# A change to a kernel

A Trainium2 kernel in Tile. Each change is traced through the code before it is run; then its result is given, and at the end why.

## The inputs

From the reference program:

~~~python
D_MODEL = 1024
BATCH = 1
SEQ = 1024
DEPTH = 1
D_CONV = D_MODEL // 2
D_POOL = D_MODEL // 2
D_SC = D_MODEL // 2
CONV_A_K = 31
SC_K = 3
POOL_WINDOWS = (2, 4, 8, 16)
N_POOL_GROUPS = len(POOL_WINDOWS)
POOL_GROUP_DIM = D_POOL // N_POOL_GROUPS
POOL_OUT_DIM = D_MODEL // N_POOL_GROUPS
MAX_WINDOW = max(POOL_WINDOWS)
N_BRANCH = 3
PROJ_SPLITS = (D_CONV, 2 * D_CONV, 2 * D_CONV + D_POOL, 2 * D_CONV + D_POOL + D_SC,
               2 * D_CONV + D_POOL + 2 * D_SC, 2 * D_CONV + D_POOL + 3 * D_SC)
D_IN_PROJ = 2 * D_CONV + D_POOL + 3 * D_SC + N_BRANCH * D_MODEL
N_MEM = 256
XATTN_HEADS = 4
XATTN_HEAD_DIM = D_MODEL // XATTN_HEADS
MOE_GROUPS = 4
EXPERTS_PER_GROUP = 4
N_EXPERTS = MOE_GROUPS * EXPERTS_PER_GROUP
EXPERT_TOP_K = 2
D_EXPERT = D_MODEL // 4
EPS = 1e-6
kernel_name = "hybrid_gated_conv_pool_shortconv_hiermoe"
~~~

The reference program's inputs, by name, type and shape:

~~~text
x: float32 [1, 1024, 1024]
mem: float32 [1, 256, 1024]
norm_mix_g: float32 [1, 1024]
w_in: float32 [1, 1024, 6144]
conv_a_w: float32 [1, 31, 512]
conv_a_b: float32 [1, 512]
ln_a_g: float32 [1, 512]
ln_a_b: float32 [1, 512]
w_a_out: float32 [1, 512, 1024]
w_pool_grp: float32 [1, 4, 128, 256]
pool_scale: float32 [1, 1024]
conv_c_w: float32 [1, 3, 512]
w_c_out: float32 [1, 512, 1024]
w_o: float32 [1, 1024, 1024]
norm_x_g: float32 [1, 1024]
norm_mem_g: float32 [1, 1024]
w_xq: float32 [1, 1024, 1024]
w_xkv: float32 [1, 1024, 2048]
w_xo: float32 [1, 1024, 1024]
norm_ffn_g: float32 [1, 1024]
w_rg: float32 [1, 1024, 4]
b_rg: float32 [1, 4]
w_re: float32 [1, 1024, 16]
b_re: float32 [1, 16]
w_e_gate: float32 [1, 16, 1024, 256]
w_e_up: float32 [1, 16, 1024, 256]
w_e_down: float32 [1, 16, 256, 1024]
norm_f_g: float32 [1024]
~~~

## The kernel

This version passes the check below. Parts that the changes do not touch are left out, as marked.

~~~python
from contextlib import ExitStack
import concourse.bass as bass
import concourse.tile as tile
from concourse import mybir
from concourse.bass import ds
from concourse.masks import make_identity
from concourse._compat import with_exitstack
F32 = mybir.dt.float32
F32R = mybir.dt.float32r
BF16 = mybir.dt.bfloat16
I32 = mybir.dt.int32
AF = mybir.ActivationFunctionType
OP = mybir.AluOpType
# ... lines 14 to 16 left out
P = 128
H = P // 2
D = 1024
S = 1024
KD = D // P
NT = S // P
NMEM = 256
NH = 4
NE = 16
# ... lines 26 to 28 left out
EPS = 1e-6
BIG = 1e30
NBLK = S // P
ORDER = [0, 4, 8, 12, 1, 5, 9, 13, 2, 6, 10, 14, 3, 7, 11, 15]
NF = 13
NB_MORE = NF * (NBLK - 2) + (NE - NF) * NBLK
# ... lines 35 to 41 left out
class Split:
    def __init__(self, hi, lo):
        self.hi = hi
        self.lo = lo
    def __getitem__(self, i):
        return Split(self.hi[i], self.lo[i])
def mm3(nc, outs, lhs, rhs, first, last):
    for o, r in zip(outs, rhs):
        nc.tensor.matmul(o, lhsT=lhs.hi, rhs=r.hi, start=first, stop=False)
    for o, r in zip(outs, rhs):
        nc.tensor.matmul(o, lhsT=lhs.hi, rhs=r.lo, start=False, stop=False)
    for o, r in zip(outs, rhs):
        nc.tensor.matmul(o, lhsT=lhs.lo, rhs=r.hi, start=False, stop=last)
class Stream:
# ... lines 56 to 67 left out
    def load_to(self, n):
        n = min(n, len(self.items))
        while self.n_dma < n:
            i = self.n_dma
            src = self.items[i][0]
# ... lines 73 to 76 left out
            r = r[:, :src.shape[1]]
            self.queue.dma_start(r, src)
            self.raw[i] = r
            self.n_dma += 1
    def split_to(self, n):
# ... lines 82 to 84 left out
        while self.n_split < n:
            i = self.n_split
            pool, th, tl, nb = self.rings_of(i)
            hi = pool.tile([P, D], F32R, tag=th, bufs=nb, name=f"wh{i}")
            lo = pool.tile([P, D], F32R, tag=tl, bufs=nb, name=f"wl{i}")
            raw = self.raw.pop(i)
            w = raw.shape[1]
            hi = hi[:, :w]
            lo = lo[:, :w]
            g = self.items[i][1]
            if g is None:
                e_hi, e_lo = self.units_of(i)
                if e_hi is nc.scalar:
                    e_hi.copy(hi, raw)
                else:
                    e_hi.tensor_copy(hi, raw)
                e_lo.tensor_tensor(lo, raw, hi.bitcast(F32), op=OP.subtract)
            else:
                nc.scalar.activation(hi, raw, AF.Copy, scale=g)
                nc.vector.scalar_tensor_tensor(lo, raw, g, hi.bitcast(F32), op0=OP.mult, op1=OP.subtract)
            self.got[i] = Split(hi, lo)
# ... lines 106 to 110 left out
def kernel_body(ctx: ExitStack, tc: tile.TileContext, x, mem, rows, cols, w_in, w_ac,
# ... lines 112 to 114 left out
    pe, act, dve, pool_e = nc.tensor, nc.scalar, nc.vector, nc.gpsimd
    dram = ctx.enter_context(tc.tile_pool(name="dram", bufs=1, space=DRAM))
    kv_d = dram.tile([4, P, D], F32, name="kv_d")
    x1_d = dram.tile([S, D], F32, name="x1_d")
    t_d = dram.tile([S + P, D], F32, name="t_d")
    x2_d = dram.tile([S + P, D], F32, name="x2_d")
# ... lines 121 to 126 left out
    small = ctx.enter_context(tc.tile_pool(name="small", bufs=2))
# ... lines 128 to 137 left out
    ident2 = colt[:, 0:H]
# ... lines 139 to 141 left out
    def rstd_of(ss, name, n=1, y=None, base=EPS):
        pool = small if y is None else mo
        v = pool.tile([P, NT], F32, tag="v", bufs=2, name=f"v_{name}")[:, :n]
        if y is None:
            y = pool.tile([P, NT], F32, tag="y", bufs=2, name=f"y_{name}")[:, :n]
        pool_e.tensor_scalar(v, ss, 1.0 / D, base, op0=OP.mult, op1=OP.add)
        pool_e.tensor_tensor(y, v, minus_half[:, :n], op=OP.pow)
        return y
    def sumsq(src, junk, name):
        ss = small.tile([P, 1], F32, tag="ss", name=f"ss_{name}")
        act.activation(junk, src, AF.Square, accum_out=ss)
        return ss
    def transposes(src, name, n=8):
        ps = acc_tile(f"tr_{name}")
        for k in range(n):
            pe.transpose(ps[:, k * P:(k + 1) * P], src[:, k * P:(k + 1) * P], ident)
        return ps
    def split_into(dst, src):
        act.copy(dst.hi, src)
        dve.tensor_tensor(dst.lo, src, dst.hi.bitcast(F32), op=OP.subtract)
# ... lines 162 to 167 left out
    hT = Split(hpool.tile([P, KD, S], F32R, name="hTh"), hpool.tile([P, KD, S], F32R, name="hTl"))
# ... lines 169 to 174 left out
    def load_rows(key, src, queue):
        t = pp.tile([P, D], F32, tag="xr", bufs=5, name=f"xr_{key}")
        xr[key] = t
        queue.dma_start(t, src)
# ... lines 179 to 186 left out
    st.units_of = lambda i: (act, pool_e if i in (0, 7, 9, 11, 13, 15) else dve)
    make_identity(nc, ident)
    dve.memset(onesm, 1.0 / 512)
    dve.memset(epst, EPS)
    pool_e.memset(minus_half, -0.5)
# ... lines 192 to 200 left out
    def prep_square(key, b, i, n):
        if i == 0:
            sums[b] = small.tile([P, n], F32, tag="ssb", name=f"ssb{b}")
        act.activation(junk, xr[key], AF.Square, accum_out=sums[b][:, i:i + 1])
    def prep_rstd(b, n):
        rstds[b] = rstd_of(sums[b], b, n)
# ... lines 207 to 219 left out
    for h in range(2):
        src = {4 * h + k: mps[h][:, k * NMEM:(k + 1) * NMEM] for k in range(4)}
        for k in src:
            act.activation(memT.hi[:, k, :], src[k], AF.Copy, scale=col("gm", k))
        if h == 0:
            st.split_to(1)
        for k in src:
            dve.scalar_tensor_tensor(memT.lo[:, k, :], src[k], col("gm", k), memT.hi[:, k, :].bitcast(F32),
                                     op0=OP.mult, op1=OP.subtract)
# ... lines 229 to 234 left out
    nc.sync.dma_start(g_mix, rows[0:1, :].to_broadcast([P, D]))
# ... lines 236 to 241 left out
        ps = sm.tile([P, 512], F32, tag="sm", name="rbm_ps")
# ... lines 243 to 296 left out
    for c in range(16):
# ... lines 298 to 304 left out
        if c == 0:
            for k in range(KD):
                pe.matmul(o, lhsT=w.hi[:, k * P:(k + 1) * P], rhs=memT.hi[:, k, :], start=k == 0, stop=False)
                pe.matmul(o, lhsT=w.hi[:, k * P:(k + 1) * P], rhs=memT.lo[:, k, :], start=False, stop=False)
            for k in range(KD):
                pe.matmul(o, lhsT=w.lo[:, k * P:(k + 1) * P], rhs=memT.hi[:, k, :], start=False, stop=k == KD - 1)
# ... lines 311 to 320 left out
        if c % 4 == 3:
            ev = pp.tile([P, D], F32, tag="ev", bufs=2, name=f"kvev{c}")
            dve.tensor_tensor(ev.rearrange("p (c m) -> p c m", c=4), ps.rearrange("p (c m) -> p c m", c=4),
                              rbm[:, None, :].to_broadcast([P, 4, NMEM]), op=OP.mult)
# ... lines 325 to 339 left out
    pool_e.memset(zeros, 0.0)
    fillers = []
    def fill(n):
        for _ in range(n):
            if fillers:
                fillers.pop(0)()
    conv = [ap_.tile([P, S], F32, name=f"conv{i}") for i in range(4)]
    def queue_conv(i, glu):
        def tap0():
            dve.tensor_scalar(conv[i], glu[:, 0:S], col("conv_w", i * TAPS), col("conv_b", i),
                              op0=OP.mult, op1=OP.add)
        fillers.append(tap0)
        for k in range(1, TAPS):
            fillers.append(lambda k=k: dve.scalar_tensor_tensor(
                conv[i], glu[:, k:k + S], col("conv_w", i * TAPS + k), conv[i], op0=OP.mult, op1=OP.add))
# ... lines 355 to 377 left out
    def stage_a(i):
        proj(("in", T_AG + i), ev_sig(("a", i)), 5)
        def ev(ps):
            glu = ap_.tile([P, PADA + S], F32, tag="glu", bufs=2, name=f"glu{i}")
            pool_e.memset(glu[:, 0:PADA], 0.0)
            dve.tensor_tensor(glu[:, PADA:PADA + S], ps, sig.pop(("a", i)), op=OP.mult)
            queue_conv(i, glu)
        proj(("in", T_AV + i), ev, 5)
    def stage_p(g):
        w = 2 << g
        bh = mp.tile([P, S], F32R, tag="bh", bufs=4, name=f"ph{g}")
        bl = mp.tile([P, S], F32R, tag="bl", bufs=4, name=f"pl{g}")
        pooled = Split(bh, bl)
        def ev_u(ps):
            u = tmp_tile(f"u{g}", D + PADP)
            pool_e.memset(u[:, 0:PADP], 0.0)
            act.copy(u[:, PADP:], ps)
            s = u
            lo = 0
            sh = 1
            while sh < w:
                nx = tmp_tile(f"s{g}_{sh}", D + PADP)
                dve.tensor_tensor(nx[:, lo + sh:], s[:, lo + sh:], s[:, lo:D + PADP - sh], op=OP.add)
                lo += sh
# ... lines 402 to 404 left out
            dve.scalar_tensor_tensor(r, s[:, PADP:], 1.0 / w, u[:, PADP:], op0=OP.mult, op1=OP.subtract)
            c0 = CW["cinv"] + g * 16
            dve.tensor_tensor(r[:, 0:16], s[:, PADP:PADP + 16], colt[:, c0:c0 + 16], op=OP.mult)
            dve.tensor_tensor(r[:, 0:16], r[:, 0:16], u[:, PADP:PADP + 16], op=OP.subtract)
# ... lines 409 to 424 left out
    def stage_c1(i):
        loc = {}
        def ev_x(ps):
            t = tmp_tile(f"cx{i}")
            act.copy(t, ps)
            loc["x"] = t
        def ev_c(ps):
            p = tmp_tile(f"cp{i}", 2 + S)
            pool_e.memset(p[:, 0:2], 0.0)
            dve.tensor_tensor(p[:, 2:2 + S], ps, loc["x"], op=OP.mult)
            c = tmp_tile(f"cc{i}")
            dve.tensor_scalar(c, p[:, 0:S], col("conv_c", 3 * i), None, op0=OP.mult)
            for k in (1, 2):
                dve.scalar_tensor_tensor(c, p[:, k:k + S], col("conv_c", 3 * i + k), c, op0=OP.mult, op1=OP.add)
            loc["c"] = c
        def ev_b(ps):
            c = loc["c"]
            dve.tensor_tensor(c, ps, c, op=OP.mult)
            b = Split(mp.tile([P, S], F32R, tag="bh", bufs=4, name=f"cbh{i}"),
                      mp.tile([P, S], F32R, tag="bl", bufs=4, name=f"cbl{i}"))
# ... lines 445 to 449 left out
    def stage_out(br, tg, j, bvec):
        proj(("in", tg + j), ev_sig((br, j)), 4)
        def mm():
            w = mst.get(W_ITEM[("out", br, j // 2)])
            ps = acc_tile(f"pso{br}_{j}")
# ... lines 455 to 458 left out
        def mm_halves():
            w = mst.get(W_ITEM[("out", br, j // 2)])
            pss = []
            for c0 in (0, 512):
                ps = sm.tile([P, 512], F32, tag="sm", name=f"pso{br}_{j}_{c0}")
# ... lines 464 to 468 left out
        def ev_halves(pss):
            s = k8(sig.pop((br, j)))
            for h, ps in enumerate(pss):
# ... lines 472 to 474 left out
                (pool_e if h else dve).tensor_tensor(mg, mg, sh, op=OP.add)
# ... lines 476 to 478 left out
        def ev(ps):
            s = sig.pop((br, j))
            dve.tensor_tensor(s, ps, s, op=OP.mult)
            dve.tensor_tensor(chan_of(j), chan_of(j), k8(s), op=OP.add)
        steps.append((W_ITEM[("out", br, j // 2)], mm, ev, 1))
    sbr = []
    def ln_queue():
        loc = {}
        def sum4(dst, srcs):
            dve.tensor_tensor(dst, srcs[0], srcs[1], op=OP.add)
            return [lambda s=s: dve.tensor_tensor(dst, dst, s, op=OP.add) for s in srcs[2:]]
        def f_sum():
            loc["t"] = tmp_tile("lnsum")
            dve.tensor_tensor(loc["t"], conv[0], conv[1], op=OP.add)
        def f_add(i):
            dve.tensor_tensor(loc["t"], loc["t"], conv[i], op=OP.add)
# ... lines 495 to 498 left out
        def f_cen(i, h):
            sl = conv[i][:, h * 512:(h + 1) * 512]
            dve.tensor_tensor(sl, sl, loc["mean", h], op=OP.subtract)
        def f_sq(i):
            q = tmp_tile(f"lnsq{i}")
            act.activation(q, conv[i], AF.Square)
            if i == 0:
                loc["t"] = q
            else:
                dve.tensor_tensor(loc["t"], loc["t"], q, op=OP.add)
# ... lines 509 to 515 left out
        def f_newton(h):
# ... lines 517 to 521 left out
            for _ in range(2):
                dve.scalar_tensor_tensor(q, var, EPS, y, op0=OP.add, op1=OP.mult)
                dve.tensor_tensor(q, q, y, op=OP.mult)
                dve.tensor_scalar(q, q, -0.5, 1.5, op0=OP.mult, op1=OP.add)
# ... lines 526 to 561 left out
    def split_s():
        fill(len(fillers))
        for i in range(4):
            b = Split(mp.tile([P, S], F32R, tag="bh", bufs=4, name=f"sh{i}"),
                      mp.tile([P, S], F32R, tag="bl", bufs=4, name=f"sl{i}"))
# ... lines 567 to 571 left out
    for n, (wi, mm, ev, nf) in enumerate(steps):
# ... lines 573 to 582 left out
        if n == 2:
            for dst in (t_d, x2_d, out):
                nc.sync.dma_start(dst[S:S + P, :], zeros)
# ... lines 586 to 588 left out
        ps = mm()
# ... lines 590 to 592 left out
    rp = ctx.enter_context(tc.tile_pool(name="rp", bufs=1, reuse_waits="tile"))
# ... lines 594 to 596 left out
    atp = att.enter_context(tc.tile_pool(name="atp", bufs=1, reuse_waits="tile"))
    pool_e.memset(atp.tile([P, 64], F32, name="shift"), 0.0)
# ... lines 599 to 616 left out
    def raw_of_ring(i):
# ... lines 618 to 620 left out
        return (ringp, "raw2", 4) if q < 7 else (mo, "raw3", N_RAW3)
    ast.raws_of = raws_of
    def units_of(i):
        if i in (EW + 4, EW + 5, EW + 7):
            return act, pool_e
# ... lines 626 to 655 left out
    cnti = rp.tile([P, NE + 4], I32, name="cnti")
    cntf = rp.tile([P, NE + 4], F32, name="cntf")
    res = {}
    def res_load(g, src):
        t = atp.tile([P, D], F32, tag="res", bufs=3, name=f"res{g}")
        nc.sync.dma_start(t, src[(g % NT) * P:(g % NT + 1) * P, :])
        res[g] = t
    def routing_loads():
        nc.sync.dma_start(grow, rows[1:2, :].to_broadcast([P, D]))
        nc.sync.dma_start(w_rt, w_r)
        nc.sync.dma_start(b_rt, b_r.to_broadcast([P, 20]))
        small_int = dict(allow_small_or_imprecise_dtypes=True)
        pool_e.iota(iota256, pattern=[[1, 256]], base=0, channel_multiplier=0, **small_int)
        pool_e.iota(desc, pattern=[[-1, NE]], base=NE, channel_multiplier=0, **small_int)
        pool_e.iota(tokp[:, 0, :], pattern=[[0, NT]], base=0, channel_multiplier=1, **small_int)
        pool_e.iota(tokp[:, 1, :], pattern=[[P, NT]], base=0, channel_multiplier=0, **small_int)
        pool_e.iota(idxf, pattern=[[0, 2], [0, NE]], base=S, channel_multiplier=1, **small_int)
        for k in range(2):
            pool_e.iota(tokr[:, k, :, 1:3], pattern=[[P, NT], [P, 2]], base=-S, channel_multiplier=0, **small_int)
        pool_e.iota(trif, pattern=[[1, P]], base=0, channel_multiplier=-1, **small_int)
    def routing_consts():
# ... lines 677 to 679 left out
        dve.tensor_tensor(ident2, ident[:, 0:H], ident[:, H:P], op=OP.add)
# ... lines 681 to 685 left out
    def act_split(name):
        return Split(atp.tile([P, KD, P], F32R, tag="ah", bufs=2, name=f"ah{name}"),
                     atp.tile([P, KD, P], F32R, tag="al", bufs=2, name=f"al{name}"))
# ... lines 689 to 691 left out
    def post_norm(ps, g, dst, key):
        r = res[g]
        dve.tensor_tensor(r, ps, r, op=OP.add)
# ... lines 695 to 698 left out
    def w_norm(t):
        x1, xn, ss = live.pop(("x1", t))
        dve.tensor_scalar(xn, x1, rstd_of(ss, f"w{t}"), None, op0=OP.mult)
# ... lines 702 to 704 left out
    def tr_back(key, t):
        ps = transposes(live.pop((key, t)), f"{key}{t}")
        act.copy(slot(t), k8(ps))
    def post_s(ps, t):
# ... lines 709 to 714 left out
        for h in range(NH):
            sl = slice(h * NMEM, (h + 1) * NMEM)
            act.activation(pr[:, sl], ps[:, sl], AF.Exp, scale=sc, bias=mx[:, h:h + 1],
                           accum_out=sums[:, h:h + 1])
        live["e", t] = pr, sums
    def s_norm(t):
        pr, sums = live.pop(("e", t))
        dve.reciprocal(sums, sums)
        for h in range(NH):
            sl = slice(h * NMEM, (h + 1) * NMEM)
            dve.tensor_scalar(pr[:, sl], pr[:, sl], sums[:, h:h + 1], None, op0=OP.mult)
        live["s", t] = pr
    def post_v(ps, t):
        x2, xn, ss = post_norm(ps, 16 + t, x2_d, "v")
        r = rstd_of(ss, f"v{t}")
# ... lines 730 to 742 left out
    def v_tr(t):
        ps = transposes(res[16 + t], f"v{t}")
        tT = row_tile(f"tT{t}")
        act.copy(tT, ps)
# ... lines 747 to 754 left out
    def v_choice(t, pr):
        dve.scalar_tensor_tensor(lg[:, t, :], pr[:, 0:20], live.pop(("v", t)), b_rt, op0=OP.mult, op1=OP.add)
        gsel = sml.tile([P, 4], F32, tag="gsel", name=f"gsel{t}")
        first_max(lg[:, t, 0:4], 4, gs[:, t, :], gm[:, t:t + 1], f"g{t}")
        dve.tensor_scalar(gsel, gs[:, t, :], -1.0, BIG, op0=OP.add, op1=OP.mult)
        ml = sml.tile([P, 4, 4], F32, tag="ml", name=f"ml{t}")
        dve.tensor_tensor(ml, lg[:, t, 4:20].rearrange("p (g e) -> p g e", g=4),
                          gsel[:, :, None].to_broadcast([P, 4, 4]), op=OP.add)
        mlf = ml.rearrange("p g e -> p (g e)")
        first_max(mlf, NE, s1[:, t, :], m1[:, t:t + 1], f"a{t}")
        dve.scalar_tensor_tensor(mlf, s1[:, t, :], -2.0 * BIG, mlf, op0=OP.mult, op1=OP.add)
        first_max(mlf, NE, s2[:, t, :], m2[:, t:t + 1], f"b{t}")
        both = sml.tile([P, NE], BF16, tag="both", name=f"both{t}")
        dve.tensor_tensor(both, s1[:, t, :], s2[:, t, :], op=OP.add)
        live["both", t] = both
    def v_rank(t):
# ... lines 771 to 774 left out
        dve.tensor_tensor(msum, msum, both, op=OP.add)
        junk = sml.tile([P, NE], F32, tag="junk", name=f"junk{t}")
        si = []
        for k, s in ((0, s1), (1, s2)):
            dve.scalar_tensor_tensor(junk, s[:, t, :], 1.0, prk[:, 0:NE], op0=OP.mult, op1=OP.mult,
                                     accum_out=r12[:, k, t:t + 1])
        for k in range(2):
            dve.tensor_scalar(tokr[:, k, t, 0:1], r12[:, k, t:t + 1], -1.0, tokp[:, 0, t:t + 1], op0=OP.mult, op1=OP.add)
        for k in range(2):
            dve.tensor_scalar(oneh[:, k, t, :], iota256, r12[:, k, t:t + 1], None, op0=OP.is_equal)
        for k, s in ((0, s1), (1, s2)):
            si.append(sml.tile([P, 3, NE], BF16, tag=f"si{k}", name=f"si{k}_{t}"))
            dve.tensor_tensor(si[k], s[:, t:t + 1, :].to_broadcast([P, 3, NE]),
                              tokr[:, k, t, :, None].to_broadcast([P, 3, NE]), op=OP.mult)
        live["tok", t] = si
    def v_slots(t):
# ... lines 791 to 799 left out
        dve.tensor_tensor(dst, flat, pi[:, 0:2 * NE], op=OP.add)
# ... lines 801 to 809 left out
        ps = acc_tile(f"{name}{t}")
# ... lines 811 to 824 left out
        ps = gemm("w", t, w, mid)
# ... lines 826 to 835 left out
    for i in range(KD):
        wq = ast.get(I_WQ + i)
        ps = acc_tile(f"A{i}")
# ... lines 839 to 847 left out
        act.activation(a.hi, ps, AF.Copy, scale=col("gx", i))
        dve.scalar_tensor_tensor(a.lo, ps, col("gx", i), a.hi.bitcast(F32), op0=OP.mult, op1=OP.subtract)
# ... lines 850 to 857 left out
        ps = gemm("s", t, wa, mid)
# ... lines 859 to 876 left out
        ps = acc_tile(f"VW{j}")
# ... lines 878 to 900 left out
        ps = gemm("v", t, wv, mid)
# ... lines 902 to 913 left out
    ss = small.tile([P, 1], F32, tag="ss", name="ss_v7a")
    ss2 = small.tile([P, 1], F32, tag="ss", name="ss_v7b")
    ph = [acc_tile(f"v7_{h}")[:, 0:512] for h in range(2)]
    seven = {}
    def cols(h):
        return slice(h * 512, (h + 1) * 512)
    def add_half(h):
        dve.tensor_tensor(x2[:, cols(h)], ph[h], x2[:, cols(h)], op=OP.add)
        act.activation(xn[:, cols(h)], x2[:, cols(h)], AF.Square, accum_out=(ss, ss2)[h])
        (dve if h else pool_e).tensor_tensor(xgr[:, cols(h)], x2[:, cols(h)], grow[:, cols(h)], op=OP.mult)
    def tr_half(h):
        if not h:
            seven["tr"] = acc_tile("tr_v7")
        for k in range(4 * h, 4 * h + 4):
            pe.transpose(seven["tr"][:, k * P:(k + 1) * P], x2[:, k * P:(k + 1) * P], ident)
        act.copy(tT7[:, cols(h)], seven["tr"][:, cols(h)])
    steps = {0: [lambda: v_rank(5)], 2: [lambda: v_tr(6)], 5: [lambda: v_logits(6)], 8: [lambda: add_half(0)],
             9: [lambda: v_slots(5)], 11: [lambda: v_rank(6), lambda: v_norm(6)], 13: [lambda: tr_half(0)]}
    for h in range(2):
        for k in range(KD):
            mm3(nc, [ph[h]], a[:, k, :], [wv[k][:, cols(h)]], k == 0, k == KD - 1)
            for f in steps.get(8 * h + k, []):
                f()
    ast.load_to(EW + 2 * T7)
    add_half(1)
    nc.sync.dma_start(x2_d[T7 * P:, :][0:P, :], x2)
    pool_e.tensor_scalar(ss, ss, 1.0 / D, EPS, op0=OP.mult, op1=OP.add)
    rstd7 = rstd_of(ss2, "v7", base=ss)
    rt7 = sm.tile([P, 512], F32, tag="sm", name="rt7")
    logits(rt7, tT7, range(4))
    tr_half(1)
    v_slots(6)
    act.activation(xn, xgr, AF.Copy, scale=rstd7)
    act.dma_start(t_d[T7 * P:S, :], xn)
    logits(rt7, tT7, range(4, 8))
    live["v", T7] = rstd7
    v_choice(T7, rt7)
    v_rank(7)
    v_slots(7)
    ET = mybir.EngineType
    CALC = [ET.PE, ET.Activation, ET.DVE]
    CALC_P = CALC + [ET.Pool]
    pc = sm.tile([P, 512], F32, tag="sm", name="pc")
    pe.matmul(pc[:, 0:NE], lhsT=ones, rhs=msum, start=True, stop=True)
    SLOTS = {"y": (0, 1, 2)}
    mslots = {"y": 0}
    x_free, x_slot = [3, 4, 5, 6, 7], {}
    def mslot(kind):
        i = SLOTS[kind][mslots[kind] % len(SLOTS[kind])]
        mslots[kind] += 1
        return merged[:, i, :]
    xg = {}
    def tok_of_slot(e, b):
        return toki[:, b, ORDER[e]:ORDER[e] + 1]
    def w_of_slot(e, b):
        return wslot[:, b, ORDER[e]:ORDER[e] + 1]
    wtwice = gs.rearrange("p t g -> p (t g)")[:, 0:NE]
    def w_twice(e):
        return wtwice[:, ORDER[e]:ORDER[e] + 1]
    def count_of(e, engines):
        return nc.values_load(cnti[0:1, ORDER[e]:ORDER[e] + 1], engines=engines, min_val=0, max_val=S)
    def by_rows(e, b, move, n=None):
        idx = tok_of_slot(e, b)
        if b == 0 or n:
            n = n or P
            move(n, idx[0:n])
            return
        with tc.If(count_of(e, [ET.Pool]) > P + H) as cmp:
            move(P, idx)
        with cmp.Else():
            move(H, idx[0:H])
    def gather_rows(dst, src, e, b, n=None):
        by_rows(e, b, n=n, move=lambda n, idx: pool_e.indirect_dma_start(
            out=dst[0:n], out_offset=None, in_=src[:, :], in_offset=bass.IndirectOffsetOnAxis(ap=idx, axis=0)))
    def add_rows(ys, idx):
        pool_e.indirect_dma_start(out=x2_d[:, :], out_offset=bass.IndirectOffsetOnAxis(ap=idx, axis=0),
                                  in_=ys, in_offset=None, compute_op=OP.add)
    def gather(e, b):
        x_slot[e, b] = x_free.pop(0)
        xg[e, b] = merged[:, x_slot[e, b], :]
        gather_rows(xg[e, b], t_d, e, b)
    def gathered_used(e, b):
# ... lines 996 to 1003 stand in the diff
            gather(e, 1)
    gather_second(0)
    gather(1, 0)
    gather_second(1)
    def x_tr(src, ps):
        for k in range(KD):
            pe.transpose(ps[k // 4][:, k % 4 * P:(k % 4 + 1) * P], src[:, k * P:(k + 1) * P], ident)
    def x_split(ps, dst):
        for h in range(2):
            split_into(dst[h], ps[h].rearrange("p (k c) -> p k c", k=4))
    def x_in(src, ps, dst):
        x_tr(src, ps)
        x_split(ps, dst)
    def gate_up(xs, w, ps):
        for h in range(2):
            for x, y in (("hi", "hi"), ("hi", "lo"), ("lo", "hi")):
                for k in range(4):
                    c0 = (k % 2) * 512
                    pe.matmul(ps, lhsT=getattr(xs[h], x)[:, k, :], rhs=getattr(w[2 * h + k // 2], y)[:, c0:c0 + 512],
                              start=(h, k, x, y) == (0, 0, "hi", "hi"), stop=(h, k, x) == (1, 3, "lo"))
        return ps
    wfull = xpool.tile([P, 2, NT, NE], F32, name="wfull")
    wpart = xpool.tile([P, 2, NT, 3, NE], BF16, name="wpart")
    gv = xpool.tile([P, NT], F32, name="gv")
    e4 = xpool.tile([P, NT, 4], F32, name="e4")
    dve.tensor_tensor(e4, lg[:, :, 0:4], gm[:, :, None].to_broadcast([P, NT, 4]), op=OP.subtract)
    act.activation(e4, e4, AF.Exp)
    dve.tensor_tensor(m2, m2, m1, op=OP.subtract)
    act.activation(m2, m2, AF.Exp)
    act.activation(cntf[:, NE + 1:NE + 2], cntf[:, NE + 1:NE + 2], AF.Silu)
    dve.tensor_reduce(gv, e4, axis=AX.X, op=OP.add)
    dve.tensor_scalar(m1, m2, 1.0, None, op0=OP.add)
    dve.tensor_tensor(gv, gv, m1, op=OP.mult)
    dve.reciprocal(w12[:, 0, :], gv)
    dve.tensor_tensor(w12[:, 1, :], w12[:, 0, :], m2, op=OP.mult)
    for k, s in ((0, s1), (1, s2)):
        dve.tensor_tensor(wfull[:, k], s, w12[:, k, :, None].to_broadcast([P, NT, NE]), op=OP.mult)
    for c in range(3):
        dve.tensor_copy(wpart[:, :, :, c, :], wfull)
        if c < 2:
            dve.tensor_tensor(wfull, wfull, wpart[:, :, :, c, :], op=OP.subtract)
    ast.split_to(EW + 6)
    xp = act_split("x0")
    xs0 = [xp[:, 4 * h:4 * h + 4, :] for h in range(2)]
    pxe = [acc_tile(f"xe0_{h}")[:, 0:512] for h in range(2)]
    warm = sm.tile([P, 512], F32, tag="sm", name="warm")
    for _ in range(8):
        pe.matmul(warm, lhsT=ones, rhs=oneh[:, 0, 0:2, :].rearrange("p t s -> p (t s)"), start=True, stop=True)
    x_tr(xg[0, 0], pxe)
    gathered_used(0, 0)
    pw = sm.tile([P, 512], F32, tag="sm", name="pw")
    for b in range(2):
        o = pw[:, b * 3 * NE:(b + 1) * 3 * NE]
        for k in range(2):
            for t in range(NT):
                pe.matmul(o, lhsT=oneh[:, k, t, b * P:(b + 1) * P],
                          rhs=wpart[:, k, t].rearrange("p c e -> p (c e)"),
                          start=k == 0 and t == 0, stop=k == 1 and t == NT - 1)
    x_split(pxe, xs0)
    pw3 = pw[:, 0:6 * NE].rearrange("p (b c e) -> p b c e", b=2, c=3)
    dve.tensor_copy(wslot, pw3[:, :, 0, :])
    for c in (1, 2):
        dve.tensor_tensor(wslot, wslot, pw3[:, :, c, :], op=OP.add)
    dve.tensor_copy(wtwice[0:H, :], wslot[0:H, 1, :])
    dve.tensor_copy(wtwice[H:P, :], wslot[0:H, 1, :])
    ast.split_to(EW + 10)
    ast.load_to(EW + 18)
    w = [ast.get(EW + q) for q in range(6)]
    gu0 = gate_up(xs0, w, acc_tile("gu0")[:, 0:512])
    att.close()
    mo = ctx.enter_context(tc.tile_pool(name="mo", bufs=1, reuse_waits="tile"))
    def xs_tile(name):
        return [Split(mo.tile([P, 4, P], F32R, tag=f"xh{h}", bufs=2, name=f"xh{h}_{name}"),
                      mo.tile([P, 4, P], F32R, tag=f"xl{h}", bufs=2, name=f"xl{h}_{name}")) for h in range(2)]
    def act_of(ps, name):
        sg = mo.tile([P, 256], F32, tag="sg", bufs=2, name=f"sg{name}")
        act.activation(sg, ps[:, 0:256], AF.Silu)
        dve.tensor_tensor(sg, sg, ps[:, 256:512], op=OP.mult)
        return sg
    def gate_up_out(e, ps):
        if e == 0:
            gather(2, 0)
            gather_second(2)
            return act_of(ps, f"{e}")
        ast.split_to(EW + 6 * e + 8)
        ast.load_to(EW + 6 * e + 23)
        return act_of(ps, f"{e}")
    def next_in(e, ps):
        xs = xs_tile(f"{e + 1}")
        x_in(xg[e + 1, 0], ps, xs)
        gathered_used(e + 1, 0)
        if e + 3 <= NE - 1:
            gather(e + 3, 0)
        return xs
    ast.load_to(EW + 23)
    sg = gate_up_out(0, gu0)
    xs1 = xs_tile("0b")
    xs0 = next_in(0, [sm.tile([P, 512], F32, tag="sm", name=f"xe1_{h}") for h in range(2)])
    psums.close()
    bank = ctx.enter_context(tc.tile_pool(name="bank", bufs=1, space=PSUM))
    def bank_tile(name, tag="bank"):
        t = bank.tile([P, 512], F32, tag=tag, bufs={"bank": 5, "at": 1, "y": 2}[tag], name=name)
        return t
    def bank_pair(name, tag="bank"):
        return [bank_tile(f"{name}_{h}", tag) for h in range(2)]
    at_all = bank_tile("at", "at")
    def act_tiles(name):
        return (at_all,
                Split(mo.tile([P, 2 * P], F32R, tag="aTh", bufs=3, name=f"aTh{name}"),
                      mo.tile([P, 2 * P], F32R, tag="aTl", bufs=3, name=f"aTl{name}")))
    def act_tr(sg, ps, aT):
        for f in range(2):
            pe.transpose(ps[:, f * P:(f + 1) * P], sg[:, f * P:(f + 1) * P], ident)
        split_into(aT, ps[:, 0:2 * P])
    def down(ps, aT, w, h, fs=(0, 1)):
        for f in fs:
            mm3(nc, [ps[h]], aT[:, f * P:(f + 1) * P],
                [w[4 + f][:, h * 512:(h + 1) * 512]], f == 0, f == 1)
    def x_split_half(ps, dst):
        for h in range(2):
            src = ps[h].rearrange("p (k c) -> p k c", k=4)[:, :, 0:H]
            xh = dst[h].hi
            act.copy(xh[:, :, 0:H], src)
            dve.tensor_tensor(xh[:, :, H:P], src, xh[:, :, 0:H].bitcast(F32), op=OP.subtract)
    def gate_up_half(xs, w, ps):
        for h in range(2):
            for y in ("hi", "lo"):
                for k in range(4):
                    c0 = (k % 2) * 512
                    pe.matmul(ps, lhsT=xs[h].hi[:, k, :], rhs=getattr(w[2 * h + k // 2], y)[:, c0:c0 + 512],
                              start=(h, k, y) == (0, 0, "hi"), stop=(h, k, y) == (1, 3, "lo"))
        return ps
# ... lines 1136 to 1142 stand in the diff
        act.activation(s, ps[:, 0:P], AF.Silu)
# ... lines 1144 to 1149 stand in the diff
        for h in range(2):
            for f in range(2):
                for y in ("hi", "lo"):
                    pe.matmul(ps[h], lhsT=aT.hi[:, f * P:(f + 1) * P], rhs=getattr(w[4 + f], y)[:, h * 512:(h + 1) * 512],
                              start=(f, y) == (0, "hi"), stop=(f, y) == (1, "lo"))
    def put_half(ps, e, buf):
        last_ones = e >= NF
        ys = fin[e, 1] if last_ones else mslot("y")
# ... lines 1158 to 1168 stand in the diff
    def y_out(ps, e, b):
        ys = mslot("y")
        for h in range(2):
            yh = ys[:, h * 512:(h + 1) * 512]
            if h == 1:
                dve.tensor_scalar(yh, ps[h], w_of_slot(e, b), None, op0=OP.mult)
            else:
                act.activation(yh, ps[h], AF.Copy, scale=w_of_slot(e, b))
        by_rows(e, b, lambda n, idx: add_rows(ys[0:n], idx), n=P)
    grow2 = mo.tile([P, D], F32, name="grow2")
    fjunk = mo.tile([P, D], BF16, name="fjunk")
# ... lines 1180 to 1188 stand in the diff
        pool, tag, nb = raw_of_ring(N_ITEMS + t)
        nat[t] = pool.tile([P, D], F32, tag=tag, bufs=nb, name=f"nat{t}")
        nc.sync.dma_start(nat[t], x2_d[t * P:(t + 1) * P, :])
    def norm_squares(*ts):
        for t in ts:
            act.activation(fjunk, nat[t], AF.Square, accum_out=nsum[:, t:t + 1])
    def norm_rstd(t0, t1):
        rstd_of(nsum[:, t0:t1], f"n{t0}", t1 - t0, nrstd[:, t0:t1])
    def norm_scale(*ts):
        for t in ts:
            r = nrstd[:, t:t + 1]
            dve.scalar_tensor_tensor(nat[t], nat[t], r, grow2, op0=OP.mult, op1=OP.mult)
            nc.sync.dma_start(out[t * P:(t + 1) * P, :], nat[t])
    def f_home(e, b):
        if (e, b) in ((NF, 0), (NF, 1), (NF + 1, 0)):
            return 2 * (e - NF) + b
        return x_slot[{(NF + 1, 1): (NF, 1), (NE - 1, 0): (NE - 1, 0), (NE - 1, 1): (NF + 1, 1)}[e, b]]
    def rows_in(e, b, n=None):
        t = merged[:, f_home(e, b), :]
        gather_rows(t, x2_d, e, b, n)
        fin[e, b] = t
    def rows_out(dst, e, b, n=None):
        def move(n, idx):
            pool_e.memset(between, 0.0)
            i = pool_e.indirect_dma_start(
                out=dst[:, :], out_offset=bass.IndirectOffsetOnAxis(ap=idx, axis=0), in_=fin[e, b][0:n], in_offset=None,
                bounds_check=S - 1, oob_is_err=False)
            for j in scatters:
                tc.declare_no_dep(i.ins, j.ins, reason="different rows")
            scatters.append(i)
        by_rows(e, b, n=n, move=move)
    def final_add(ps, e, b):
        for h in range(2):
            f = fin[e, b][:, h * 512:(h + 1) * 512]
            dve.scalar_tensor_tensor(f, ps[h], w_of_slot(e, b), f, op0=OP.mult, op1=OP.add)
    def y_keep(ps, e):
        staged[e] = merged[:, x_slot[NF + 1, 0], :]
        act.activation(staged[e][:, 0:512], ps[0], AF.Copy, scale=w_of_slot(e, 0))
        dve.tensor_scalar(staged[e][:, 512:1024], ps[1], w_of_slot(e, 0), None, op0=OP.mult)
# ... lines 1228 to 1243 stand in the diff
        elif e < NF:
            y_out(ps, e, b)
        elif (e, b) == (NF, 0):
            y_keep(ps, e)
        else:
            final_add(ps, e, b)
        if b and NF <= e < E2:
            final_squares(e, b)
            final_rstd(e, b)
            final_scale(e, b)
    E0, E1, E2 = NF, NF + 1, NE - 1
# ... lines 1255 to 1275 stand in the diff
        n, q = (H, "h") if half else (P, "")
        src = xg[e, 1]
        xb = bank_pair(f"xb{q}{e}")
        x_tr(src, xb)
        (x_split_half if half else x_split)(xb, xs1)
        if last:
            down(yps, *last, 0, (0,))
        if e >= NF:
            rows_in(e, 1, n)
        act_tr(sg, pa, aT)
        hook(e, "act")
        if last and own:
            down(yps, *last, 0, (1,))
            down(yps, *last, 1)
            put(yps, e - 1, 0)
        hook(e, "put")
        gu1 = (gate_up_half if half else gate_up)(xs1, w, bank_tile(f"gub{q}{e}"))
        if half:
            act_half(gu1, e, src)
        else:
            sg1 = act_of(gu1, f"b{e}")
        hook(e, "gate")
        if last and not own:
            down(yps, *last, 0, (1,))
            if not half:
                down(yps, *last, 1, (0,))
        pa1, aT1 = act_tiles(f"b{q}{e}")
        if own:
            yp0 = bank_pair(f"ya{q}{e}")
            down(yp0, aT, w, 0)
# ... lines 1306 to 1312 stand in the diff
            if half:
                down(yp0, aT, w, 1)
            hook(e, "act1")
            put(yp0, e, 0)
        else:
            hook(e, "act1")
        hook(e, "put0")
        if last and not own:
# ... lines 1321 to 1327 stand in the diff
            down(yp1, aT1, w, 1)
        put(yp1, e, 1, src if half else None)
        if end:
            final_squares(e, 1)
            final_rstd(e, 1)
            hook(e, "late")
            final_scale(e, 1)
            rows_out(out, e, 1, n)
    def one_block(e):
        own = e in (NF - 1, E2)
        if last:
            down(yps, *last, 0)
        act_tr(sg, pa, aT)
        hook(e, "act")
        if last:
            down(yps, *last, 1)
            put(yps, e - 1, 0)
        hook(e, "put")
        hook(e, "gate")
        hook(e, "act1")
        if own:
            yp0 = bank_pair(f"yc{e}")
            down(yp0, aT, w, 0)
            down(yp0, aT, w, 1)
            put(yp0, e, 0)
        hook(e, "put0")
        hook(e, "late")
    last = None
    for e in range(NE):
        own, end = e in (NF - 1, E2), e == E2
        w = [ast.get(EW + 6 * e + q) for q in range(6)]
        if e:
            sg = gate_up_out(e, gate_up(xs0, w, bank_tile(f"gu{e}", "bank" if e > 1 else "y")))
            xs1 = xs0
            if not end:
                xs0 = next_in(e, bank_pair(f"xe{e + 1}"))
        if e == NF - 3:
            nc.sync.dma_start(grow2, rows[2:3, :].to_broadcast([P, D]))
        hook(e, "pre")
        yps = bank_pair(f"y{e}", "y") if last else None
        if e:
            pa, aT = act_tiles(f"{e}")
        begun = dict(mslots)
        n_e = count_of(e, CALC_P + [ET.SP] if end else CALC_P)
        with tc.If(n_e > P) as cmp:
            with tc.If(n_e > P + H) as cmp2:
                two_blocks(e, False)
            used = dict(mslots)
            mslots.update(begun)
            with cmp2.Else():
                two_blocks(e, True)
        mslots.update(begun)
        with cmp.Else():
            one_block(e)
        mslots.update(used)
        gathered_used(e, 1)
        if e + 3 <= E2:
            gather_second(e + 3)
        ast.split_to(EW + 6 * e + 12)
        ast.load_to(EW + 6 * e + 26)
        if e == NF - 1:
            rows_in(E0, 0)
            for t in range(NT):
                norm_load(t)
        hook(e, "end")
        last = None if own else (aT, w)
    with tc.If(nc.values_load(cnti[0:1, NE:NE + 1], min_val=0, max_val=S) > 2 * P):
        oxs = xs_tile("o")
        oraw = [merged[:, q, :] for q in range(7)]
        ow = [Split(ringp.tile([P, D], F32R, tag="wh9", bufs=NB, name=f"owh{q}"),
                    ringp.tile([P, D], F32R, tag="wl9", bufs=NB, name=f"owl{q}")) for q in range(6)]
        bt = mo.tile([P, 2], I32, name="bt")
        bw = mo.tile([P, 6], I32, name="bw")
        pos = oraw[4].rearrange("p (i k t) -> p i k t", k=2, t=NT)
        posm, posd, over = pos[:, 0], pos[:, 1], pos[:, 2]
        posi = pos[:, 3].bitcast(I32)
        base, first, ojunk = [oraw[5][:, q * NE:(q + 1) * NE] for q in range(3)]
        entry = oraw[6][:, 0:4 * NT].bitcast(I32).rearrange("p (k t c) -> p k t c", k=2, t=NT)
        small_int = dict(allow_small_or_imprecise_dtypes=True)
        n_of = [NBLK - 2] * NF + [NBLK] * (NE - NF)
# ... lines 1408 to 1412 left out
        pool_e.memset(f_tok, 0.0)
        pool_e.iota(f_tok[:, :, 0:1], pattern=[[0, NB_MORE], [0, 1]], base=S, channel_multiplier=1, **small_int)
        for e in range(NE):
            pool_e.iota(f_row[:, b0_of[e]:b0_of[e] + n_of[e], :], pattern=[[0, n_of[e]], [P, 6]], base=e * 6 * P,
# ... lines 1417 to 1419 left out
        pool_e.dma_start(blk_d[0:NB_MORE * P, :].rearrange("(f p) c -> p f c", p=P), i_tok)
        pool_e.dma_start(row_d.rearrange("(f p) c -> p f c", p=P), i_row)
        for e in range(NE):
            f0 = (NBLK - n_of[e]) * P
            pool_e.memset(base[:, ORDER[e]:ORDER[e] + 1], float(b0_of[e] * P - f0))
            pool_e.memset(first[:, ORDER[e]:ORDER[e] + 1], float(f0))
        pool_e.iota(posd, pattern=[[0, 2], [0, NT]], base=NB_MORE * P, channel_multiplier=1, **small_int)
        for k, s in ((0, s1), (1, s2)):
            for t in range(NT):
                for v, o in ((base, posm), (first, over)):
                    dve.scalar_tensor_tensor(ojunk, s[:, t, :], 1.0, v, op0=OP.mult, op1=OP.mult,
                                             accum_out=o[:, k, t:t + 1])
        dve.tensor_tensor(posm, posm, r12, op=OP.add)
        dve.tensor_tensor(posm, posm, posd, op=OP.subtract)
        dve.tensor_tensor(over, r12, over, op=OP.is_ge)
        dve.tensor_tensor(posm, posm, over, op=OP.mult)
        dve.tensor_tensor(posi, posm, posd, op=OP.add)
        for k in range(2):
            dve.tensor_tensor(entry[:, k, :, 0], tokp[:, 0, :], tokp[:, 1, :], op=OP.add)
        dve.tensor_copy(entry[:, :, :, 1].bitcast(F32), w12)
        for k in range(2):
            for t in range(NT):
                pool_e.indirect_dma_start(
# ... lines 1443 to 1445 left out
        with tc.For_i(0, NB_MORE * P, P) as r:
            pool_e.dma_start(bt, blk_d[ds(r, P), :])
            pool_e.dma_start(bw, row_d[ds(r, P), :])
            rv = nc.values_load(bt[0:1, 0:1], min_val=0, max_val=S + P)
            with tc.If(rv < S):
                for q in range(6):
                    pool_e.indirect_dma_start(out=oraw[1 + q], out_offset=None, in_=w_rows[:, :],
                                              in_offset=bass.IndirectOffsetOnAxis(ap=bw[:, q:q + 1], axis=0))
                pool_e.indirect_dma_start(out=oraw[0], out_offset=None, in_=t_d[:, :],
# ... lines 1455 to 1469 left out
        norm_squares(*range(NT))
        norm_rstd(0, NT)
        norm_scale(*range(NT))
_ARGS = ["x", "mem", "rows", "cols", "w_in", "w_ac", "w_pool", "w_o", "w_q", "w_kv", "w_xo", "w_r", "b_r", "w_e"]
def _layout(inputs):
# ... lines 1475 to 1506 left out
    a["w_e"] = np.concatenate([gu, v["w_e_down"][0].reshape(NE, 2, P, D)], axis=1)[ORDER]
    return {n: np.ascontiguousarray(a[n]) for n in _ARGS}
def kernel(**inputs):
# ... lines 1510 to 1517 left out
    args.append(nc.dram_tensor("out_0_dram", (S + P, D), F32, kind="ExternalOutput").ap())
# ... lines 1519 to 1521 left out
    return np.asarray(r.results[0]["out_0_dram"])[:S].reshape(1, S, D)
~~~

## The check

Each version is built for the chip and then run in the instruction-level simulator with its race detector on. The run must end, and the outputs must be finite and agree with the reference within bounds. A version can fail by a data race, a semaphore race, a deadlock, NaN or inf, wrong values, a read of memory that it has not written, or a refusal by the build. The simulator fills memory that was never written with NaN and refuses most reads of bytes that still belong to an earlier tile. Tile gives a tile its slot at its first write; tiles of one tag take their slots in the order in which the code first writes them, while other ready work may be reordered; a deadlock over slots is found when the kernel is built.

## Change 1, to the kernel above

~~~diff
--- before.py
+++ after.py
@@ -996,8 +996,10 @@
         x_free.append(x_slot[e, b])
     gather(0, 0)
     dve.tensor_copy(cntf[:, 0:NE], pc[:, 0:NE])
+    dve.memset(cntf[:, NE:], 0.0)
     dve.tensor_reduce(cntf[:, NE:NE + 1], cntf[:, 0:NE], axis=AX.X, op=OP.max)
-    dve.memset(cntf[:, NE + 1:], 0.0)
+    dve.tensor_tensor(cntf[:, NE + 2:NE + 3], cntf[:, ORDER[NF]:ORDER[NF] + 1], cntf[:, ORDER[NF + 1]:ORDER[NF + 1] + 1],
+                      op=OP.max)
     dve.tensor_copy(cnti, cntf)
     def gather_second(e):
         with tc.If(count_of(e, [ET.Pool]) > P):
@@ -1136,7 +1138,7 @@
     def act_half(ps, e, buf):
         act.copy(buf[:, 0:256], ps[:, 0:256])
         dve.tensor_scalar(buf[:, 256:512], ps[:, 256:512], w_twice(e), None, op0=OP.mult)
-    def act_tr_half(buf, ps, aT):
+    def act_tr_half(buf, ps, aT, apart):
         for f in range(4):
             pe.matmul(ps[:, f * H:(f + 1) * H], lhsT=buf[:, f * P:(f + 1) * P], rhs=ident2, start=True, stop=True)
         s, a = buf[:, 512:640], buf[:, 640:768]
@@ -1144,6 +1146,12 @@
         dve.tensor_tensor(a, s, ps[:, P:2 * P], op=OP.mult)
         ah = aT.hi.rearrange("p (f c) -> p f c", f=2)
         a = a.rearrange("p (f c) -> p f c", f=2)
+        if apart:
+            a2 = a[:, :, None, :].to_broadcast([P, 2, 2, H])
+            ah, al = [t.rearrange("p (f r c) -> p f r c", f=2, r=2) for t in (aT.hi, aT.lo)]
+            act.copy(ah, a2)
+            dve.tensor_tensor(al, a2, ah.bitcast(F32), op=OP.subtract)
+            return
         act.copy(ah[:, :, 0:H], a)
         dve.tensor_tensor(ah[:, :, H:P], a, ah[:, :, 0:H].bitcast(F32), op=OP.subtract)
     def down_half(ps, aT, w):
@@ -1158,11 +1166,10 @@
         for h in range(2):
             c = slice(h * 512, (h + 1) * 512)
             yh = ys[0:H, c]
-            act.copy(buf[0:H, c], ps[h][H:P, :])
             if last_ones:
                 dve.tensor_tensor(yh, ps[h][0:H, :], yh, op=OP.add)
-                dve.tensor_tensor(yh, buf[0:H, c], yh, op=OP.add)
             else:
+                act.copy(buf[0:H, c], ps[h][H:P, :])
                 dve.tensor_tensor(yh, ps[h][0:H, :], buf[0:H, c], op=OP.add)
         if not last_ones:
             by_rows(e, 1, lambda n, idx: add_rows(ys[0:n], idx), n=H)
@@ -1180,9 +1187,9 @@
     pa, aT = act_tiles("0")
     nsum = mo.tile([P, NT], F32, name="nsum")
     nrstd = mo.tile([P, NT], F32, name="nrstd")
-    fsum = mo.tile([P, NE - NF, 2, 2], F32, name="fsum")
+    fsum = mo.tile([P, 2, NE - NF], F32, name="fsum")
     between = mo.tile([P, 1], F32, name="between")
-    frstd = mo.tile([P, NE - NF, 2], F32, name="frstd")
+    frstd = mo.tile([P, 2, NE - NF], F32, name="frstd")
     N_ITEMS = EW + 6 * NE
     nat, fin, staged, scatters = {}, {}, {}, []
     def norm_load(t):
@@ -1228,16 +1235,13 @@
     def kept_add(e):
         dve.tensor_tensor(fin[e, 0], fin[e, 0], staged[e], op=OP.add)
     def final_squares(e, b):
-        for h in range(2):
-            f = fin[e, b][:, h * 512:(h + 1) * 512]
-            act.activation(fjunk[:, 0:512], f, AF.Square, accum_out=fsum[:, e - NF, b, h:h + 1])
-    def final_rstd(e, b):
-        ss = fsum[:, e - NF, b]
-        pool_e.tensor_scalar(ss[:, 0:1], ss[:, 0:1], 1.0 / D, EPS, op0=OP.mult, op1=OP.add)
-        rstd_of(ss[:, 1:2], f"f{e}_{b}", 1, frstd[:, e - NF, b:b + 1], base=ss[:, 0:1])
+        act.activation(fjunk, fin[e, b], AF.Square, accum_out=fsum[:, b, e - NF:e - NF + 1])
+    def final_rstd(e, b, n=1):
+        c = slice(e - NF, e - NF + n)
+        rstd_of(fsum[:, b, c], f"f{e}_{b}", n, frstd[:, b, c])
     def final_scale(e, b):
         f = fin[e, b]
-        dve.scalar_tensor_tensor(f, f, frstd[:, e - NF, b:b + 1], grow2, op0=OP.mult, op1=OP.mult)
+        dve.scalar_tensor_tensor(f, f, frstd[:, b, e - NF:e - NF + 1], grow2, op0=OP.mult, op1=OP.mult)
     def put(ps, e, b, half=None):
         if half is not None:
             put_half(ps, e, half)
@@ -1255,21 +1259,24 @@
     def hook(e, place):
         for f in HOOKS.get((e - NE, place), []):
             f()
-    def rows_of(e):
-        with tc.If(count_of(e, [ET.Pool]) > P):
-            rows_out(out, e, 1)
+    def second_rows_out():
+        n = nc.values_load(cnti[0:1, NE + 2:NE + 3], engines=[ET.Pool], min_val=0, max_val=S)
+        with tc.If(n > P):
+            rows_out(out, E0, 1, P)
+            rows_out(out, E1, 1, P)
+    def finish(e):
+        final_scale(e, 0)
         rows_out(out, e, 0)
     HOOKS = {
         (-3, "end"): [lambda: rows_in(E1, 0)],
         (-2, "end"): [lambda: rows_in(E2, 0), lambda: norm_squares(0, 1), lambda: norm_rstd(0, 2)],
         (-1, "act"): [lambda: norm_squares(2, 3), lambda: norm_rstd(2, 4), lambda: norm_scale(0, 1)],
-        (-1, "put"): [lambda: kept_add(E0), lambda: norm_squares(4, 5), lambda: norm_rstd(4, 6), lambda: norm_scale(2, 3)],
-        (-1, "gate"): [lambda: norm_squares(6, 7), lambda: norm_rstd(6, 8), lambda: norm_scale(4, 5)],
-        (-1, "act1"): [lambda: final_squares(E0, 0), lambda: final_rstd(E0, 0), lambda: norm_scale(6, 7),
-                       lambda: final_squares(E1, 0), lambda: final_rstd(E1, 0), lambda: final_scale(E0, 0),
-                       lambda: rows_of(E0), lambda: final_scale(E1, 0), lambda: rows_of(E1)],
-        (-1, "put0"): [lambda: final_squares(E2, 0), lambda: final_rstd(E2, 0)],
-        (-1, "late"): [lambda: final_scale(E2, 0), lambda: rows_out(out, E2, 0)],
+        (-1, "put"): [lambda: kept_add(E0), lambda: norm_squares(4), lambda: norm_scale(2, 3)],
+        (-1, "gate"): [lambda: norm_squares(5), lambda: norm_rstd(4, 6)],
+        (-1, "act1"): [lambda: norm_scale(4, 5), lambda: norm_squares(6, 7), lambda: norm_rstd(6, 8)],
+        (-1, "put0"): [lambda: norm_scale(6, 7), lambda: final_squares(E0, 0), lambda: final_squares(E1, 0),
+                       lambda: final_squares(E2, 0), lambda: final_rstd(E0, 0, 3)],
+        (-1, "late"): [second_rows_out, lambda: finish(E0), lambda: finish(E1), lambda: finish(E2)],
     }
     def two_blocks(e, half):
         own, end = e in (NF - 1, E2), e == E2
@@ -1306,7 +1313,7 @@
             if not half:
                 down(yp0, aT, w, 1)
         if half:
-            act_tr_half(src, pa1, aT1)
+            act_tr_half(src, pa1, aT1, e >= NF)
         else:
             act_tr(sg1, pa1, aT1)
         if own:
@@ -1321,7 +1328,7 @@
             down(yps, *last, 1, (0, 1) if half else (1,))
             put(yps, e - 1, 0)
         yp1 = bank_pair(f"yb{q}{e}")
-        if half:
+        if half and e < NF:
             down_half(yp1, aT1, w)
         else:
             down(yp1, aT1, w, 0)
~~~

### Trace

1. The hunks in order.
 - Counts: `dve.memset(cntf[:, NE:], 0.0)` moves ahead of the reduce. A new max over two counts goes to column `NE + 2` of `cntf`, then into `cnti`.
 - `act_tr_half`: a flag `apart`. When true, 4-D views of `aT.hi` and `aT.lo` (tags `aTh`, `aTl`, 3 slots each) are both filled.
 - `put_half`: for `last_ones`, the ACT copy of PSUM partitions 64 to 127 and the second add go.
 - `fsum` and `frstd` become `[P, 2, 3]`.
 - `final_squares` does one ACTIVATE over 1024 columns. `final_rstd` takes n.
 - Hooks: norm work is redistributed, `rows_of` becomes `second_rows_out` and `finish`.
 - `two_blocks`: passes `e >= NF`, and uses `down` instead of `down_half` there.

2. Counts. `cntf` is `[P, NE + 4]`, 20 columns. The copy fills 0 to 15 and the memset 16 to 19. The reduce reads 0 to 15 and writes 16, after the memset in program order. Would the memset erase the maximum? No, it now precedes it. The new op reads `ORDER[13]` = 7 and `ORDER[14]` = 11, the columns that `count_of(13)` and `count_of(14)` use, and writes column 18. `dve.tensor_copy(cnti, cntf)` follows, so `cnti[0:1, 18:19]` is written before its load. The neighbouring ops chain write to read on VectorE, where the Trainium skill's VectorE page says that DRAIN alone does not make that safe. Tile emits the wait from the overlap on `cntf`. The later Silu works in place on column 17, which the memset zeroed.

3. Shapes in `apart`. `a` is `buf[:, 640:768]`, 128 columns, viewed `[P, 2, 64]`. `a2` has free steps (64, 0, 1) and counts (2, 2, 64). `aT.hi` is `[P, 256]`, and `(f r c)` with f = 2, r = 2 gives c = 64. Is the broadcast operand legal? It has three free dims after the partition dim, within the 3-D patterns that the skill gives for `tensor_tensor`. All SBUF operands start at partition 0. `ah.bitcast(F32)` reads what `act.copy` has just written on another engine, and Tile orders that. Both outputs are F32R, as `split_into` makes them.

4. Arithmetic of `apart`. With f = 0, columns 0 to 63 and 64 to 127 of `hi` both hold hi(a), and `lo` likewise holds a − hi. `down` slices `aT[:, f * P:(f + 1) * P]`, so PSUM partitions 0 to 63 get hi·whi + hi·wlo + lo·whi, the whole product, and 64 to 127 repeat it. The old form needed both halves added, and `put_half` now adds only `ps[h][0:H, :]`. Does any e mix the two forms? `last_ones` is `e >= NF`, the flag is `e >= NF`, and `down_half` runs for `half and e < NF`. All three agree for e = 12 (old form) and e = 13, 14, 15 (new). The old form's lo·wlo term is dropped, as in every full block. The routing weight is already in through `w_twice(e)` in `act_half`.

5. Accumulation in `down`. For each h, `mm3` starts with `f == 0` and stops at `f == 1`, on its own bank `ps[h]`. The order is hi·hi (start), hi·lo, lo·hi for f = 0, then three more without start. No other group is open in those banks. `w[4]` and `w[5]` are still held, because the full branch reads them at the same point.

6. Slots of `aTl`. The half branch now writes a `lo` tile that it formerly never wrote. Live at e = 14: `last`'s aT, this e's aT, and aT1, which is 3 of 3. The full branch's aT1 and the half branch's aT1 are traced in turn, and the first has no reader after its branch, so its slot serves the second. `aTh` has the same sequence of tiles and lifetimes, since its `hi` was written in both branches. Readers of `last` are `down` calls in the same branch, and neither form of aT1 is waited for by them. No cycle appears.

7. `put_half` for e ≥ 13. `ys = fin[e, 1]`, whose rows 0 to 63 come from `rows_in(e, 1, n)` with n = 64. PSUM is one input, SBUF the other, both starting at partition 0. `buf` columns are no longer used as scratch there.

8. `fsum`. Writers: `fsum[:, b, e-NF:e-NF+1]`. For b = 0 these are columns 0, 1, 2 from E0, E1, E2, all in the "put0" hook, just before `final_rstd(E0, 0, 3)` reads `fsum[:, 0, 0:3]`. For b = 1, each e reads its own column after its own squares. `rstd_of` gives `v` `[:, :3]` and `frstd[:, 0, 0:3]` matching shapes, with `base=EPS` an immediate. `fjunk` is `[P, D]`, wide enough for the single ACTIVATE. The sum over 1024 equals the former sum of two halves. No old 4-D index into `fsum` remains in the printed lines.

9. Is every final add before its squares? At e = 15 own is true. `put(yps, 14, 0)` runs before hook "put" in both bodies, giving `fin[E1, 0]`. `kept_add(E0)` is in "put". `put(yp0, 15, 0)` runs before "put0". `fin[E1, 0]` and `fin[E2, 0]` were gathered at the ends of e = 13 and e = 14. All three are complete at "put0".

10. Norm work. Squares 0,1 and rstd 0:2 at −2 end; squares 2,3, rstd 2:4, scale 0,1 at "act"; squares 4, scale 2,3 at "put"; squares 5, rstd 4:6 at "gate"; scale 4,5, squares 6,7, rstd 6:8 at "act1"; scale 6,7 at "put0". Each rstd follows both its squares, each scale its rstd, and each t from 0 to 7 is stored once. All eight stores to `out` are traced before any scatter in "late", so the scatters overwrite the stale rows. The no-dep declaration covers only scatter against scatter, leaving store against scatter ordered by Tile.

11. `second_rows_out`. Suppose count(E0) = 150 and count(E1) = 100. The block scatters both. What does E1's second block write? With n = P, `by_rows` goes straight to `move(128, idx)`. Empty slots carry `idxf`, based at S with one per partition, so 1024 and up. `bounds_check=S - 1, oob_is_err=False` drops them. The lines turning ranks into `toki` are partly left out, but block 0 with fewer than 128 tokens already depends on the same rule. For count 150, rows 22 to 127 of E0's second block are dropped likewise, so unscaled or old bytes in partitions 64 to 127 never reach `out`.

12. Are the source bytes of an untaken block written? `fin[E0, 1]` is slot 1 of `merged`, used by `mslot("y")`. `fin[E1, 1]` is slot `x_slot[13, 1]`, one of 3 to 7, and the five slots received block-0 gathers: (0,0), (0,1) and on from a list of five, recycled over sixteen experts. They belong to the one tile `merged`, so no earlier tile's bytes are read.

13. Do the fin buffers survive until "late"? At e = 15 `rows_in(15, 1)` writes slot `x_slot[14, 1]`. `fin[E1, 1]` holds `x_slot[13, 1]`, freed only at the end of e = 13, after `gather_second(15)` had taken its slot at the end of e = 12. So `x_slot[15, 1]`, written by `act_half`, is a different one. Slots 0, 1 and 2 get no `y` after e = 12. Nothing overwrites them.

14. Scatter against scatter without a dependency. ORDER puts experts 7, 11, 15 at e = 13, 14, 15, in three groups, and `v_choice` masks both choices to one group, so the rows differ. Padding rows are dropped. `second_rows_out` loads its value on Pool only, and its body has only Pool memset and Pool DMA. `final_scale(E0, 1)` and `final_scale(E1, 1)` ran in their own `put`, before this read. `finish` scales each block before its scatter.

15. Weighing. No fault was found on the printed lines. The riskiest new access is the unconditional 128-row scatter of both second blocks when only one expert exceeds 128; `bounds_check=S - 1, oob_is_err=False` closes it. Next is the doubled `aT` layout, closed by the matching `e >= NF` tests. A residual risk lies in how the builder treats the stepped broadcast and the nested block. The forecast is a pass.

Verdict before the run: it passes the check (chance of passing: 86 in 100).

### Result

The version passed the check. It also gave the right result on a Trainium2 chip.

## Why change 1 passed

A near version read memory that it had not written, or went out of bounds:

~~~text
RuntimeError: Attempt to read data for sbuf tensor aThbh15_12649 (id: 1269) accessed memory that's potentially conflicting with
  - aTh12_11486 (line 1114, id: 1180)
~~~

From that version to this one:

~~~diff
--- before.py
+++ after.py
@@ -1147,7 +1147,12 @@
         ah = aT.hi.rearrange("p (f c) -> p f c", f=2)
         a = a.rearrange("p (f c) -> p f c", f=2)
-        al = aT.lo.rearrange("p (f c) -> p f c", f=2)[:, :, 0:H] if apart else ah[:, :, H:P]
+        if apart:
+            a2 = a[:, :, None, :].to_broadcast([P, 2, 2, H])
+            ah, al = [t.rearrange("p (f r c) -> p f r c", f=2, r=2) for t in (aT.hi, aT.lo)]
+            act.copy(ah, a2)
+            dve.tensor_tensor(al, a2, ah.bitcast(F32), op=OP.subtract)
+            return
         act.copy(ah[:, :, 0:H], a)
-        dve.tensor_tensor(al, a, ah[:, :, 0:H].bitcast(F32), op=OP.subtract)
+        dve.tensor_tensor(ah[:, :, H:P], a, ah[:, :, 0:H].bitcast(F32), op=OP.subtract)
     def down_half(ps, aT, w):
         for h in range(2):
~~~

The easiest place to break is the move of the half block of `e >= NF` from `down_half` to `down`. `down` passes `aT[:, f * P:(f + 1) * P]` to `mm3`, so for each f the matmuls load all 128 columns of `hi` or of `lo`, although only 64 rows are distinct.

`act.copy(ah, a2)`, with `a2` broadcast to `[P, 2, 2, H]`, and the subtract into `al` fill 2 × 2 × 64 = 256 columns of both tiles. PSUM partitions 0 to 63 then hold the full product, and `put_half` reads only `ps[h][0:H, :]`.

The near version wrote `ah[:, :, 0:H]` and `aT.lo...[:, :, 0:H]`: columns 0 to 63 and 128 to 191. Columns 64 to 127 and 192 to 255 of `aThbh15` stayed unwritten, in a slot that `aTh12` had used, and the message names that pair. The reader is likely the `down` matmul; the message names no instruction. The old form wrote its `lo` part into `ah[:, :, H:P]`, which covered those columns of `hi`, and `down_half` never read `aT.lo`.

The deciding rule, that most reads may not touch bytes still belonging to an earlier tile, is the checker's and comes from the check's description and the message. In the near version those columns would reach only PSUM rows 64 to 127, which `put_half` ignores; its chip run is not run.

The trace in hindsight. The forecast was right. Step 4 decided it, with step 3: both 64-column halves of `hi` and `lo` are written, `down` reads 128 columns, and rows 0 to 63 carry the product.

Step 12 is false in "the five slots received block-0 gathers: (0,0), (0,1)". `(0,1)` is a second block, gathered only if the count exceeds 128. Tracing `x_free`, block-0 gathers reach slots 3, 5 and 7 only; slots 4 and 6 get conditional ones, and `x_slot[13, 1]` is 6. Its closing reason rests on earlier writes to `merged`, which are partly left out.

Step 11 relied on left-out lines for the padding indices. The pass settles both for the tested input, and the builder doubt in step 15; a count above 128 for only one of E0 and E1 is not shown to have run.

To carry over. When a half-filled operand tile is handed to a routine that loads all 128 columns, check that every column of both the `hi` and `lo` tiles is written, even where the resulting PSUM rows are ignored.
